# A change to a kernel

A Trainium2 kernel in Tile for eight cores. Each change is traced through the code before it is run; then its result is given, and at the end why.

## The inputs

From the reference program:

~~~python
D_MODEL = 2048
BATCH = 1
SEQ = 1024
DEPTH = 1
CHUNK = 64
MIX_WIDTH = D_MODEL
ATT_WIDTH = MIX_WIDTH // 2
HG_WIDTH = MIX_WIDTH - ATT_WIDTH
ATT_HEAD_DIM = 128
ATT_HEADS = ATT_WIDTH // ATT_HEAD_DIM
ATT_LEFT_CHUNKS = 8
ATT_BAND = ATT_LEFT_CHUNKS + 1
MAX_REL = 128
HG_EXPAND = 128
HG_HEADS = HG_WIDTH // HG_EXPAND
HG_KDIM = HG_EXPAND
HG_FDIM = HG_HEADS * HG_KDIM
HG_VDIM = HG_WIDTH // HG_HEADS
IN_SPLITS = (ATT_WIDTH, ATT_WIDTH, ATT_WIDTH, ATT_WIDTH, HG_FDIM, HG_FDIM, HG_WIDTH, HG_WIDTH)
IN_COLS = sum(IN_SPLITS)
EPS = 1e-6
kernel_name = "hymba_chunkattn_hgrn2_adaln_block"
_drawn_inputs = setup_float32
def setup_float32(seed: int = 0) -> dict:
    key = jax.random.key(0)
    ks = jax.random.split(key, 16)
    D = D_MODEL
    f32 = jnp.float32
    nrm = lambda k, s: jax.random.normal(k, s, f32)
    return {
        "x": nrm(ks[0], (BATCH, SEQ, D)),
        "c": nrm(ks[1], (BATCH, D)),
        "norm_g": 1.0 + 0.1 * nrm(ks[2], (DEPTH, D)),
        "w_ada": nrm(ks[3], (DEPTH, D, 3 * D)) * D ** -0.5,
        "b_ada": 0.01 * nrm(ks[4], (DEPTH, 3 * D)),
        "w_in": nrm(ks[5], (DEPTH, D, IN_COLS)) * D ** -0.5,
        "q_norm_g": 1.0 + 0.1 * nrm(ks[6], (DEPTH, ATT_HEAD_DIM)),
        "k_norm_g": 1.0 + 0.1 * nrm(ks[7], (DEPTH, ATT_HEAD_DIM)),
        "rel_bias": 0.5 * nrm(ks[8], (DEPTH, ATT_HEADS, 2 * MAX_REL + 1)),
        "lower_bounds": nrm(ks[9], (DEPTH + 1, HG_FDIM)),
        "hg_norm_g": 1.0 + 0.1 * nrm(ks[10], (DEPTH, HG_VDIM)),
        "w_out": nrm(ks[11], (DEPTH, MIX_WIDTH, D)) * MIX_WIDTH ** -0.5,
    }
def setup_float32(seed=0):
    import zlib
    import numpy as np
    out = dict(_drawn_inputs(seed))
    spreads = {}
    factors = {'b_ada': 5.985, 'q_norm_g': 8.0, 'k_norm_g': 8.0, 'rel_bias': 3.522, 'lower_bounds': 2.916}
    for name, (base, spread) in spreads.items():
        noise = np.random.default_rng([zlib.crc32(name.encode()), seed]).standard_normal(out[name].shape)
        drawn = base * np.exp(spread * noise) if base else spread * noise
        out[name] = __import__('jax').numpy.asarray(drawn.astype(out[name].dtype))
    for name, factor in factors.items():
        out[name] = (out[name] * factor).astype(out[name].dtype)
    return out
def setup_inputs():
    return {k: jnp.asarray(v).astype(jnp.bfloat16) for k, v in setup_float32(0).items()}
~~~

## The kernel

This version passes the check below. Parts that the changes do not touch are left out, as marked.

~~~python
import numpy as np
from concourse import bass, mybir
from concourse.libnrt import PhysicalAddress, get_dma_mask_from_physical, logical_to_physical_core_id
AF = mybir.ActivationFunctionType
ALU = mybir.AluOpType
BF = mybir.dt.bfloat16
F32 = mybir.dt.float32
U8 = mybir.dt.uint8
# ... lines 9 to 20 stand in the diff
    for l in range(5):
        h = 1 << l
        t = np.array([c for c in range(128) if (c // h) % 2 == 1])[None, :]
        ok = (s // (2 * h) == t // (2 * h)) & ((s // h) % 2 == 0)
        m[:, l] = np.tile(ok.astype(np.uint8), (1, 4))
    return m.reshape(128, 5 * 256)
def kernel(tc, ins, outs):
    import ml_dtypes
    nc = tc.nc
    out = outs[0]
    x = ins["x"][0]
    w_in = ins["w_in"][0]
    w_ada = ins["w_ada"][0]
    w_out = ins["w_out"][0]
    groups = [list(range(8))]
    SYNC = mybir.DependencyInfo(mybir.DependencyClass.Sync, mybir.DependencyReason.DATA)
    mask_dram = nc.inline_tensor(_level_masks(), name="lvl_masks")
    ident_dram = nc.inline_tensor(np.eye(128).astype(ml_dtypes.bfloat16), name="ident_c")
    fscr = nc.dram_tensor("bias_scr", [768], BF, kind="Internal")
    ET = mybir.EngineType
    def dep(inst, on, kind=SYNC):
        tc.add_manual_dep(inst.ins, on.ins.name, kind, reason="load behind this instruction")
    def store(cc, sem, dst, src, t0, n):
        flat = dst[:].rearrange("p r n c -> p r (n c)")
        for arm in tc.SwitchCoreId([ET.Pool, ET.SP], n=256):
# ... lines 46 to 49 left out
            masks = [get_dma_mask_from_physical(p, phys[0]) for p in phys]
            if rank:
                cc.remote_dma(flat[:, rank], src[:].rearrange("p n c -> p (n c)"), remote_sem=sem, pid=to.pnc, routing_id=to.rid, dma_engine_mask=masks[rank])
            else:
                cc.wait_entry_barrier(synchronizes=[flat])
                cc.wait_inc(sem, sum(m.bit_count() for m in masks[1:]), acquire=[flat])
                view = out[0].rearrange("(t p) (r c) -> p r t c", p=128, r=8)[:, :, t0:t0 + n, :]
                nc.sync.dma_start(out=view[:, 0], in_=src[:])
                for u in range(n):
                    nc.sync.dma_start(out=view[:, 1:8, u], in_=dst[:, 1:8, u])
# ... lines 60 to 238 stand in the diff
            nc.vector.tensor_scalar(lbt[:, 1:2], lbt[:, 0:1], -0.25, 0.25, op0=ALU.mult, op1=ALU.add)
            nc.vector.tensor_scalar(lbt[:, 2:3], lbt[:, 0:1], 0.25, 0.75, op0=ALU.mult, op1=ALU.add)
# ... lines 241 to 281 stand in the diff
                for c in range(4):
                    nc.tensor.matmul(G[:, c, :], lhsT=d["kb"][:, c * 128:(c + 1) * 128], rhs=d["qb"][:, c * 128:(c + 1) * 128], start=True, stop=True)
                nc.vector.tensor_tensor(d["At"][:], G[:], ident[:].unsqueeze(1).to_broadcast([128, 4, 128]), op=ALU.mult)
            def level(s, l):
                d = H[s]
                q, P, kk, At, Sf = d["q"], d["P"], d["kk"], d["At"], d["Sf"]
                h = 1 << l
                m = HT // (2 * h)
                X = wp.tile([128, HT], BF, name="X", bufs=3)
                nc.gpsimd.tensor_tensor(g4(X, h)[:, :, 0, :], g4(kk, h)[:, :, 0, :], g4(Sf, h)[:, :, 0, :], op=ALU.mult)
                nc.vector.tensor_tensor(g4(X, h)[:, :, 1, :], g4(q, h)[:, :, 1, :], g4(P, h)[:, :, 1, :], op=ALU.mult)
                nc.gpsimd.tensor_tensor(g4(Sf, h)[:, :, 0, :], g4(Sf, h)[:, :, 0, :], g4(P, h)[:, :, 1, h - 1:h].to_broadcast([128, m, h]), op=ALU.mult)
                nc.vector.tensor_tensor(g4(P, h)[:, :, 1, :], g4(P, h)[:, :, 1, :], g4(P, h)[:, :, 0, h - 1:h].to_broadcast([128, m, h]), op=ALU.mult)
                G = pw([128, 4, 64])
                for c in range(4):
                    cs = slice(c * 64 // h, (c + 1) * 64 // h)
                    nc.tensor.matmul(G[:, c, :], lhsT=X[:, c * 128:(c + 1) * 128], rhs=g4(X, h)[:, cs, 1, :], start=True, stop=True)
# ... lines 299 to 307 left out
            def finish(s):
# ... lines 309 to 312 left out
                pool_last.append(nc.gpsimd.tensor_tensor(kS[:], d["kk"][:], d["Sf"][:], op=ALU.mult))
# ... lines 314 to 318 left out
            vi = bp.tile([128, 8, 2, 128], BF, name="vi")
            def state(s):
# ... lines 321 to 324 left out
                S = wp.tile([128, 4, 128], F32, name="S", tag="Sf")
                d["S"], d["Sb"] = S, wp.tile([128, 4, 128], BF, name="Sb")
# ... lines 327 to 331 left out
                        nc.vector.scalar_tensor_tensor(S[:, c, :], prev, d["P"][:, c * 128 + 127:c * 128 + 128], pd[:, c, :], op0=ALU.mult, op1=ALU.add)
# ... lines 333 to 338 left out
            norm_last = []
            def rstd(sq):
# ... lines 341 to 343 left out
                nc.scalar.activation(r[:], p[:], AF.Ln, bias=epst[:], scale=1.0 / 128)
                norm_last.append(nc.scalar.activation(r[:], r[:], AF.Exp, scale=-0.5))
                return r
            def hg_out(s):
                d = H[s]
                po = pw([128, 4, 128])
                for c in range(4):
                    inter = d["Sb"][:, c - 1, :] if c else (H[0]["Sb"][:, 3, :] if s else None)
                    nc.tensor.matmul(po[:, c, :], lhsT=vi[:, 4 * s + c, 1, :], rhs=d["At"][:, c, :], start=True, stop=inter is None)
                    if inter is not None:
                        nc.tensor.matmul(po[:, c, :], lhsT=inter, rhs=d["qP"][:, c * 128:(c + 1) * 128], start=False, stop=True)
                d["po"] = po[:].rearrange("p c t -> p (c t)")
                d["sq"] = sumsq(d["po"])
            def hg_norm(s):
                d = H[s]
                r = rstd(d["sq"])
                d["on"] = on = wp.tile([128, HT], F32, name="on")
                nc.vector.scalar_tensor_tensor(on[:], d["po"], ogf[:], r[:], op0=ALU.mult, op1=ALU.mult)
# ... lines 362 to 368 stand in the diff
                j0 = max(0, i_ - 4)
                nk = i_ + 1 - j0
                W = nk * 128
                d["j0"], d["nk"] = j0, nk
                sc = psc.tile([128, 1024], F32, name="sc")
                lq = qT[:, s, c * 128:(c + 1) * 128]
                nc.tensor.matmul(sc[:, 0:min(W, 512)], lhsT=lq, rhs=kTf[:, j0 * 128:j0 * 128 + min(W, 512)], start=True, stop=True)
                if W > 512:
                    nc.tensor.matmul(sc[:, 512:W], lhsT=lq, rhs=kTf[:, j0 * 128 + 512:j0 * 128 + W], start=True, stop=True)
                sb = wp.tile([128, 640], F32, name="sb")
                mx = wp.tile([128, 1], F32, name="mx")
                nc.vector.tensor_tensor_reduce(out=sb[:, 0:W], in0=sc[:, 0:W], in1=bias[:, 640 - W:640], scale=1.0, scalar=-3.0e38, op0=ALU.add, op1=ALU.max, accum_out=mx[:])
                nc.vector.tensor_scalar(mx[:], mx[:], -1.0, None, op0=ALU.mult)
                d["Pm"] = Pm = wp.tile([128, 640], BF, name="Pm", tag="Pm", bufs=3)
                sm = wp.tile([128, 1], F32, name="sm")
                nc.scalar.activation(Pm[:, 0:W], sb[:, 0:W], AF.Exp, bias=mx[:], accum_out=sm[:])
                nc.vector.reciprocal(sm[:], sm[:])
                nc.vector.tensor_scalar(Pm[:, 0:W], Pm[:, 0:W], sm[:], None, op0=ALU.mult)
            def probsT(i_):
                d = A[i_]
                nk = d["nk"]
                pt = pw([128, 5, 128], BF)
                for j in range(nk):
                    nc.tensor.transpose(pt[:, j, :], d["Pm"][:, j * 128:(j + 1) * 128], ident[:])
                d["PT"] = PT = wp.tile([128, 5, 128], BF, name="PT")
                if i_ % 2:
                    nc.vector.tensor_copy(PT[:, 0:nk, :], pt[:, 0:nk, :])
                else:
# ... lines 397 to 402 stand in the diff
                nc.scalar.copy(att[s][:, c, :], pa[:])
            plan = []
            def pump():
                for f in (plan.pop(0) if plan else ()):
                    f()
            def proj(j, s):
                p = pj([128, HT])
                for k in range(16):
                    nc.tensor.matmul(p[:], lhsT=w_sb[:, TS[j], k, :], rhs=rhs(k, s), start=(k == 0), stop=(k == 15))
# ... lines 412 to 428 stand in the diff
            def qk_norm(j, s):
                p, sq = qk[j, s]
                r = rstd(sq)
# ... lines 432 to 444 stand in the diff
            def use_gate():
                pg = pw([128, 256])
                for i in range(2):
                    nc.tensor.matmul(pg[:], lhsT=ones[:], rhs=gd[:, i, :, :].rearrange("p i c -> p (i c)"), start=(i == 0), stop=(i == 1))
                gate = cp.tile([128, 256], F32, name="gate")
# ... lines 450 to 487 stand in the diff
        og = [op.tile([128, 8, n, 256], BF, name=f"og{g}") for g, (t0, n) in enumerate(OUT_GROUPS)]
        with tc.collective(replica_groups=groups, shared_outs=[t[:] for t in og], sems=len(og)) as cc:
            osend = [bp.tile([128, n, 256], BF, name=f"osend{g}") for g, (t0, n) in enumerate(OUT_GROUPS)]
            pos = [None] * len(og)
            def part(g, src, kb_):
                tile0, n = OUT_GROUPS[g]
                if kb_:
                    pos[g] = pj([128, n, 256])
                for u in range(n):
                    s, t0 = (tile0 + u) // 4, (tile0 + u) % 4 * 128
                    for r in range(8):
                        nc.tensor.matmul(pos[g][:, u, :], lhsT=src[s][:, r, t0:t0 + 128], rhs=wo[:, kb_ + r, :], start=(kb_ == 8 and u == 0 and r == 0), stop=(kb_ == 0 and u == n - 1 and r == 7))
            def emit(g):
                t0, n = OUT_GROUPS[g]
                nc.vector.tensor_tensor(osend[g][:], pos[g][:], xr[:, t0:t0 + n, :], op=ALU.add)
                store(cc, cc.sems[g], og[g], osend[g], t0, n)
            for kind, g in (("h", 0), ("a", 0), ("h", 1), ("a", 1), ("h", 2), ("a", 2), ("h", 3), ("a", 3), ("h", 4), ("a", 4)):
                if kind == "h":
                    part(g, mixh, 8)
                else:
# ... lines 508 to 514 stand in the diff
~~~

## The check

Each version is built for the chip and then run in the instruction-level simulator with its race detector on. The run must end, and the outputs must be finite and agree with the reference within bounds. A version can fail by a data race, a semaphore race, a deadlock, NaN or inf, wrong values, a read of memory that it has not written, or a refusal by the build. The simulator fills memory that was never written with NaN and refuses most reads of bytes that still belong to an earlier tile. Tile gives a tile its slot at its first write; tiles of one tag take their slots in the order in which the code first writes them, while other ready work may be reordered; a deadlock over slots is found when the kernel is built.

## Change 1, to the kernel above

~~~diff
--- before.py
+++ after.py
@@ -9,12 +9,13 @@
 ALLC = ("core_a", "core_b", "hbm")
 EPS = 1e-6
 NEG = -1.0e30
-PIECES = (1, 1, 2, 4, 4, 4)
+PIECES = (1, 1, 2, 2, 2, 2, 2, 2, 2)
+KS = 10
 HT = 512
-WARM = 7
+WARM = 2
 OUT_GROUPS = ((0, 2), (2, 2), (4, 2), (6, 1), (7, 1))
 def input_shard_spec():
-    return {"rel_bias": (None, ALLC, None), "lower_bounds": (None, ALLC)}
+    return {"rel_bias": (None, ALLC, None), "lower_bounds": (None, ALLC), "w_ada": (None, ALLC, None), "c": (None, ALLC)}
 def _level_masks():
     m = np.zeros((128, 5, 2 * HT // 4), np.uint8)
     s = np.arange(128)[:, None]
@@ -60,179 +61,274 @@
     with (
         tc.sbuf_pool(name="const", bufs=1) as cp,
         tc.sbuf_pool(name="big", bufs=1) as bp,
-        tc.psum_pool(name="pj", bufs=3) as pjp,
+        tc.psum_pool(name="pj", bufs=3, reuse_waits="tile") as pjp,
+        tc.psum_pool(name="pw", bufs=3, reuse_waits="tile") as pwp,
+        tc.psum_pool(name="psc", bufs=1, reuse_waits="tile") as psc,
     ):
         def pj(shape, dt=F32):
             return pjp.tile(shape, dt, name="pj", tag="pj")
+        def pw(shape, dt=F32):
+            return pwp.tile(shape, dt, name="pw", tag="pw")
         hpool = tc.sbuf_pool(name="hpool", bufs=1, side="right")
         hp = hpool.__enter__()
         spool = tc.sbuf_pool(name="start", bufs=1)
         sp = spool.__enter__()
-        spsum = tc.psum_pool(name="pstart", bufs=1)
-        spp = spsum.__enter__()
         pid = nc.sync.partition_id()
-        modg = bp.tile([128, 8, 4], F32, name="modg")
-        hs = [sp.tile([128, n, 128], BF, name=f"hs{i}") for i, n in enumerate(PIECES)]
+        pidv = nc.vector.partition_id()
+        modg = [bp.tile([128, 8, 16], F32, name=f"modg{j}") for j in range(3)]
         hg = [hp.tile([128, 8, n, 128], BF, name=f"hg{i}") for i, n in enumerate(PIECES)]
         mixh = [bp.tile([128, 8, HT], BF, name=f"mixh{s}") for s in range(2)]
         mixa = [bp.tile([128, 8, HT], BF, name=f"mixa{s}") for s in range(2)]
         NP = len(PIECES)
         x_sb = sp.tile([128, 2048], BF, name="x_sb")
-        prm = cp.tile([24, 128], BF, name="prm")
+        xn = sp.tile([128, 16, 128], BF, name="xn")
+        prm = cp.tile([66, 128], BF, name="prm")
         prm2 = cp.tile([5, 128], BF, name="prm2")
         ident = cp.tile([128, 128], BF, name="ident")
         rb = cp.tile([1, 257], BF, name="rb")
-        wss = sp.tile([128, 16, 2, 256], BF, name="wss")
+        wm = [sp.tile([128, 2, 2048], BF, name=f"wm{j}") for j in range(2)]
+        ws = sp.tile([128, 3, KS, 128], BF, name="ws")
         w_sb = bp.tile([128, 6, 16, 128], BF, name="w_sb")
         w_vi = bp.tile([128, 16, 2, 128], BF, name="w_vi")
         masks = cp.tile([128, 5, 256], U8, name="masks")
-        wg = bp.tile([128, 16, 256], BF, name="wg")
+        wg = bp.tile([128, 2, 2048], BF, name="wg")
         wo = bp.tile([128, 16, 256], BF, name="wo")
         xr = bp.tile([128, 8, 256], BF, name="xr")
-        wav = w_ada.rearrange("(k p) (j r c) -> p k j r c", p=128, j=3, r=8)
+        wav = w_ada.rearrange("(k p) (j c) -> p k j c", p=128, j=3)
         wiv = w_in.rearrange("(k p) (j r s) -> p k j r s", p=128, j=8, r=8)
-        TS = {4: 0, 5: 1, 0: 2, 1: 3, 3: 4, 7: 5}
+        TS = {5: 0, 4: 1, 1: 2, 0: 3, 3: 4, 7: 5}
+        PA = (5, 4, 1)
         KT = [(hg[i], u) for i, n in enumerate(PIECES) for u in range(n)]
         def load_w(j, k0, k1):
             ks = slice(k0, k1)
             dst = w_vi[:, ks, 0 if j == 2 else 1, :] if j in (2, 6) else w_sb[:, TS[j], ks, :]
             return nc.sync.dma_start(out=dst, in_=wiv[:, ks, j, bass.ds(pid, 1), :].rearrange("p k r s -> p k (r s)"))
+        def rhs(k, s):
+            t, u = KT[k]
+            return t[:, 4 * s:4 * s + 4, u, :]
+        def lhs(k, r):
+            t, u = KT[k]
+            return t[:, r, u, :]
         with tc.collective(
             replica_groups=groups,
-            shared_outs=[t[:] for t in (modg, *hg, *mixh, *mixa)],
-            sems=1 + NP + 4,
+            shared_outs=[t[:] for t in (*modg, *hg, *mixh, *mixa)],
+            sems=3 + NP + 4,
         ) as cc:
             sems = list(cc.sems)
-            def gather(dst, src, pat):
+            def gather(dst, src, pat, on=None):
                 sem = sems.pop()
                 inc = cc.remote_dma_broadcast_einops(dst, src, remote_sem=sem, repeat=pat)
                 trig = cc.last_trigger
+                if on is not None:
+                    dep(trig, on)
                 cc.wait_inc(sem, inc, acquire=[dst])
                 return trig
-            with tc.manual_schedule(engines={ET.PE, ET.DVE, ET.Activation, ET.SP, ET.Pool}):
-                nc.scalar.preload_act_table_set("exp_and_others")
-                nc.sync.dma_start(out=x_sb[:], in_=x[bass.ds(pid * 128, 128), :])
-                nc.scalar.dma_start(out=ident[:], in_=ident_dram[:, :])
-                nc.scalar.dma_start(out=prm[0:16, :], in_=ins["c"].rearrange("o (a p) -> (o a) p", p=128))
-                for k0, k1 in ((0, 8), (8, 12), (12, 16)):
-                    for j in range(2):
-                        nc.sync.dma_start(out=wss[:, k0:k1, j, :],
-                                          in_=wav[:, k0:k1, j, bass.ds(pid, 1), :].rearrange("p k r c -> p k (r c)"))
-                    if k0 == 0:
-                        nc.sync.dma_start(out=prm[16:22, :], in_=ins["b_ada"].rearrange("o (j r s p) -> o j r s p", j=3, r=8, s=2)[:, :, bass.ds(pid, 1), :, :].rearrange("o j r s p -> j (o r s) p"))
-                        nc.sync.dma_start(out=prm[22:24, :], in_=ins["norm_g"].rearrange("o (r s p) -> o r s p", r=8, s=2)[:, bass.ds(pid, 1), :, :].rearrange("o r s p -> (o r s) p"))
-                for k0, j in ((0, 4), (0, 5), (4, 4), (4, 5), (8, 4)):
-                    load_w(j, k0, k0 + 4)
-                ones = cp.tile([128, 128], BF, name="ones")
-                nc.vector.memset(ones[:], 1.0)
-                epst = cp.tile([128, 1], F32, name="epst")
-                nc.vector.memset(epst[:], EPS)
-                mhalf = cp.tile([128, 1], F32, name="mhalf")
-                nc.vector.memset(mhalf[:], -0.5)
-                misc = spp.tile([128, 512], F32, name="misc")
-                xt = [spp.tile([128, 4, 128], F32, name=f"xt{i}") for i in range(4)]
-                thc = cp.tile([128, 16], F32, name="thc")
-                xsq = sp.tile([128, 2, 1024], BF, name="xsq")
-                ssx = cp.tile([128, 2], F32, name="ssx")
-                nc.scalar.activation(xsq[:, 0, :], x_sb[:, 0:1024], AF.Square, accum_out=ssx[:, 0:1])
-                nc.vector.tensor_tensor_reduce(out=xsq[:, 1, :], in0=x_sb[:, 1024:2048], in1=x_sb[:, 1024:2048], scale=1.0, scalar=0.0, op0=ALU.mult, op1=ALU.add, accum_out=ssx[:, 1:2])
-                rsx = cp.tile([128, 1], F32, name="rsx")
-                nc.vector.tensor_tensor(rsx[:], ssx[:, 0:1], ssx[:, 1:2], op=ALU.add)
-                nc.vector.tensor_scalar(rsx[:], rsx[:], 1.0 / 2048, EPS, op0=ALU.mult, op1=ALU.add)
-                nc.gpsimd.tensor_tensor(rsx[:], rsx[:], mhalf[:], op=ALU.pow)
-                dhi = cp.tile([128, 128], BF, name="dhi")
-                dlo = cp.tile([128, 128], BF, name="dlo")
-                nc.vector.tensor_scalar(dhi[:], ident[:], rsx[:], None, op0=ALU.mult)
-                nc.vector.scalar_tensor_tensor(dlo[:], ident[:], rsx[:], dhi[:], op0=ALU.mult, op1=ALU.subtract)
-                for a in range(16):
+            start = tc.manual_schedule(engines={ET.PE, ET.DVE, ET.Activation, ET.SP, ET.Pool})
+            start.__enter__()
+            nc.scalar.preload_act_table_set("exp_and_others")
+            nc.scalar.dma_start(out=wm[1][:, :, 0:512], in_=wav[:, :, 1, 0:512])
+            nc.scalar.dma_start(out=ident[:], in_=ident_dram[:, :])
+            nc.scalar.dma_start(out=prm[0:2, :], in_=ins["c"].rearrange("o (a p) -> (o a) p", p=128))
+            nc.scalar.dma_start(out=prm[2:50, :], in_=ins["b_ada"].rearrange("o (a p) -> (o a) p", p=128))
+            nc.scalar.dma_start(out=prm[50:66, :], in_=ins["norm_g"].rearrange("o (a p) -> (o a) p", p=128))
+            for i in range(2):
+                nc.sync.dma_start(out=x_sb[:, i * 1024:(i + 1) * 1024], in_=x[bass.ds(pid * 128, 128), i * 1024:(i + 1) * 1024])
+            nc.sync.dma_start(out=wm[1][:, :, 512:1024], in_=wav[:, :, 1, 512:1024])
+            nc.sync.dma_start(out=wm[1][:, :, 1024:2048], in_=wav[:, :, 1, 1024:2048])
+            for j in PA:
+                load_w(j, 0, 2)
+            ones = cp.tile([128, 128], BF, name="ones")
+            nc.vector.memset(ones[:], 1.0)
+            epst = cp.tile([128, 1], F32, name="epst")
+            nc.vector.memset(epst[:], EPS)
+            onef = cp.tile([128, 1], F32, name="onef")
+            nc.vector.memset(onef[:], 1.0)
+            mhalf = cp.tile([128, 1], F32, name="mhalf")
+            nc.vector.memset(mhalf[:], -0.5)
+            xt = [pw([128, 4, 128]) for _ in range(3)]
+            sct = psc.tile([128, 1024], F32, name="sc")
+            xt.append(sct[:, 0:512].rearrange("p (a t) -> p a t", a=4))
+            misc = sct[:, 512:1024]
+            pprm = misc[:, 256:320].bitcast(BF)
+            nc.tensor.transpose(pprm[:, 0:66], prm[0:66, :], ident[0:66, 0:66])
+            prT = cp.tile([128, 66], F32, name="prT")
+            nc.vector.tensor_copy(prT[:], pprm[:, 0:66])
+            thc = cp.tile([128, 2], F32, name="thc")
+            nc.scalar.activation(thc[:], prT[:, 0:2], AF.Tanh, scale=0.5)
+            cact = cp.tile([128, 2], BF, name="cact")
+            nc.vector.scalar_tensor_tensor(cact[:], thc[:], 1.0, prT[:, 0:2], op0=ALU.add, op1=ALU.mult)
+            b8 = cp.tile([128, 48], F32, name="b8")
+            nc.vector.tensor_scalar(b8[:], prT[:, 2:50], 0.125, None, op0=ALU.mult)
+            nc.vector.tensor_scalar(b8[:, 16:32], b8[:, 16:32], 0.125, None, op0=ALU.add)
+            def mod_gemv(w, pm, f0, f1):
+                for f in range(f0, f1):
+                    for k in range(2):
+                        nc.tensor.matmul(pm[:, f:f + 1], lhsT=w[:, k, f * 128:(f + 1) * 128], rhs=cact[:, k:k + 1], start=(f == 0 and k == 0), stop=(f == 15 and k == 1))
+            def mod_send(pm, j):
+                m = cp.tile([128, 16], F32, name=f"msend{j}")
+                return m, nc.vector.scalar_tensor_tensor(m[:], pm, 0.5, b8[:, 16 * j:16 * j + 16], op0=ALU.mult, op1=ALU.add)
+            def mod_sum(j):
+                m = cp.tile([128, 16], F32, name=f"mod{j}")
+                nc.vector.tensor_reduce(out=m[:], in_=modg[j][:].rearrange("p r f -> p f r"), axis=mybir.AxisListType.X, op=ALU.add)
+                return m
+            xsq = sp.tile([128, 2048], BF, name="xsq")
+            ssx = cp.tile([128, 3], F32, name="ssx")
+            nc.scalar.activation(xsq[:, 0:1024], x_sb[:, 0:1024], AF.Square, scale=float(2048 ** -0.5), accum_out=ssx[:, 0:1])
+            nc.vector.tensor_tensor_reduce(out=xsq[:, 1024:1536], in0=x_sb[:, 1024:1536], in1=x_sb[:, 1024:1536], scale=1.0 / 2048, scalar=EPS, op0=ALU.mult, op1=ALU.add, accum_out=ssx[:, 1:2])
+            nc.scalar.activation(xsq[:, 1536:2048], x_sb[:, 1536:2048], AF.Square, scale=float(2048 ** -0.5), accum_out=ssx[:, 2:3])
+            rsx = cp.tile([128, 1], F32, name="rsx")
+            nc.vector.scalar_tensor_tensor(rsx[:], ssx[:, 0:1], ssx[:, 1:2], ssx[:, 2:3], op0=ALU.add, op1=ALU.add)
+            nc.gpsimd.tensor_tensor(rsx[:], rsx[:], mhalf[:], op=ALU.pow)
+            dhi = cp.tile([128, 128], BF, name="dhi")
+            dlo = cp.tile([128, 128], BF, name="dlo")
+            nc.vector.tensor_scalar(dhi[:], ident[:], rsx[:], None, op0=ALU.mult)
+            nc.vector.scalar_tensor_tensor(dlo[:], ident[:], rsx[:], dhi[:], op0=ALU.mult, op1=ALU.subtract)
+            def turn(a0, a1):
+                for a in range(a0, a1):
                     for i, d in enumerate((dhi, dlo)):
                         nc.tensor.matmul(xt[a % 2 + a // 8 * 2][:, a // 2 % 4, :], lhsT=x_sb[:, a * 128:(a + 1) * 128], rhs=d[:], start=(i == 0), stop=(i == 1))
-                pprm = misc[:, 256:288].bitcast(BF)
-                nc.tensor.transpose(pprm[:, 0:24], prm[0:24, :], ident[0:24, 0:24])
-                prT = cp.tile([128, 24], F32, name="prT")
-                nc.vector.tensor_copy(prT[:], pprm[:, 0:24])
-                nc.scalar.activation(thc[:], prT[:, 0:16], AF.Tanh, scale=0.5)
-                cact = cp.tile([128, 16], BF, name="cact")
-                nc.vector.scalar_tensor_tensor(cact[:], thc[:], 1.0, prT[:, 0:16], op0=ALU.add, op1=ALU.mult)
-                pm = misc[:, 0:4]
-                for k in range(16):
-                    for i in range(4):
-                        nc.tensor.matmul(pm[:, i:i + 1], lhsT=wss[:, k, i // 2, (i % 2) * 128:(i % 2) * 128 + 128], rhs=cact[:, k:k + 1], start=(k == 0 and i == 0), stop=(k == 15 and i == 3))
-                msend = cp.tile([128, 4], F32, name="msend")
-                nc.vector.scalar_tensor_tensor(msend[:], pm, 0.5, prT[:, 16:20], op0=ALU.mult, op1=ALU.add)
-                msend_i = nc.vector.scalar_tensor_tensor(msend[:, 2:4], msend[:, 2:4], 1.0, prT[:, 22:24], op0=ALU.add, op1=ALU.mult)
-                gather(modg[:], msend[:], "R p f -> S p R f")
-                dep(load_w(5, 8, 12), msend_i)
-                for i in range(WARM):
-                    nc.tensor.matmul(misc[:], lhsT=x_sb[:, 0:128], rhs=x_sb[:, 0:512], start=True, stop=True)
-                trig = []
-                a = 0
-                for i, n in enumerate(PIECES):
-                    for u in range(n):
-                        sc_, sh_ = modg[:, a // 2, 2 + a % 2:3 + a % 2], modg[:, a // 2, a % 2:a % 2 + 1]
-                        src = xt[a % 2 + a // 8 * 2][:, a // 2 % 4, :]
-                        if a % 2 == 0:
-                            nc.vector.tensor_scalar(hs[i][:, u, :], src, sc_, sh_, op0=ALU.mult, op1=ALU.add)
-                        else:
-                            nc.scalar.activation(hs[i][:, u, :], src, AF.Identity, bias=sh_, scale=sc_)
-                        a += 1
-                    trig.append(gather(hg[i][:], hs[i][:], "R p a t -> S p R a t"))
-                for j in (4, 5):
-                    dep(load_w(j, 12, 16), trig[0])
-                dep(nc.sync.dma_start(out=prm2[3:5, :], in_=ins["lower_bounds"][:, :]), trig[1])
-                nc.sync.dma_start(out=prm2[0:1, :], in_=ins["q_norm_g"][:, :])
-                nc.sync.dma_start(out=prm2[1:2, :], in_=ins["k_norm_g"][:, :])
-                nc.sync.dma_start(out=prm2[2:3, :], in_=ins["hg_norm_g"][:, :])
-                dep(nc.sync.dma_start(out=rb[:], in_=ins["rel_bias"].rearrange("o h n -> (o h) n")), trig[1])
-                for k0 in (0, 8):
-                    for j in (2, 6):
-                        dep(load_w(j, k0, k0 + 8), trig[2])
-                dep(nc.sync.dma_start(out=masks[:], in_=mask_dram[:, :].rearrange("p (l f) -> p l f", l=5)), trig[-1])
-                for j in (1, 0):
-                    for k0 in (0, 8):
-                        load_w(j, k0, k0 + 8)
-                for j in (7, 3):
-                    for k0 in (0, 8):
-                        load_w(j, k0, k0 + 8)
-                nc.sync.dma_start(out=wg[:], in_=wav[:, :, 2, bass.ds(pid, 1), :].rearrange("p k r c -> p k (r c)"))
-                nc.sync.dma_start(out=wo[:], in_=w_out.rearrange("(k p) (r c) -> p k r c", p=128, r=8)[:, :, bass.ds(pid, 1), :].rearrange("p k r c -> p k (r c)"))
-                nc.sync.dma_start(out=xr[:], in_=x.rearrange("(tb p) (r c) -> p tb r c", p=128, r=8)[:, :, bass.ds(pid, 1), :].rearrange("p tb r c -> p tb (r c)"))
-            spsum.__exit__(None, None, None)
-            spool.__exit__(None, None, None)
-            wpool = tc.sbuf_pool(name="work", bufs=2, reuse_waits="tile")
-            wp = wpool.__enter__()
-            wpsum = tc.psum_pool(name="pw", bufs=3, reuse_waits="tile")
-            pwp = wpsum.__enter__()
-            spsum2 = tc.psum_pool(name="psc", bufs=1, reuse_waits="tile")
-            psc = spsum2.__enter__()
-            def pw(shape, dt=F32):
-                return pwp.tile(shape, dt, name="pw", tag="pw")
-            def rhs(k, s):
-                t, u = KT[k]
-                return t[:, 4 * s:4 * s + 4, u, :]
-            def lhs(k, r):
-                t, u = KT[k]
-                return t[:, r, u, :]
-            def g4(t, h):
-                return t[:].rearrange("p (m w h) -> p m w h", w=2, h=h)
-            order = tc.manual_schedule(engines={ET.PE})
-            order.__enter__()
+            def evac(a, n=1):
+                src = xt[a % 2 + a // 8 * 2][:, a // 2 % 4:a // 2 % 4 + n, :]
+                dst = xn[:, a:a + 2 * n - 1:2, :]
+                if a % 2 == 0:
+                    nc.vector.tensor_copy(dst, src)
+                else:
+                    nc.scalar.copy(dst, src)
+            pm1 = misc[:, 0:16]
+            mod_gemv(wm[1], pm1, 0, 4)
+            turn(0, 4)
+            mod_gemv(wm[1], pm1, 4, 16)
+            turn(4, 16)
+            evac(0)
+            evac(1)
+            evac(2)
+            evac(3)
+            piece0 = [sum(PIECES[:i]) for i in range(NP + 1)]
+            def send_x(i, on=None):
+                return gather(hg[i][:], xn[:, piece0[i]:piece0[i + 1], :], "R p a t -> S p R a t", on)
+            send_x(0)
+            msend, msend_i = mod_send(pm1, 1)
+            gather(modg[1][:], msend[:], "R p f -> S p R f")
+            send_x(1)
+            send_x(2)
+            for a, n in ((4, 2), (5, 2), (8, 2), (9, 2), (12, 2), (13, 2)):
+                evac(a, n)
+            for i, (k0, k1) in enumerate(((2, 4), (4, 6))):
+                for j in PA:
+                    ld = load_w(j, k0, k1)
+                    if i == 0 and j == PA[0]:
+                        dep(ld, msend_i)
+            for i in range(WARM):
+                nc.tensor.matmul(misc[:], lhsT=x_sb[:, 0:128], rhs=x_sb[:, 0:512], start=True, stop=True)
+            sc_ = mod_sum(1)
+            nc.vector.tensor_tensor(sc_[:], sc_[:], prT[:, 50:66], op=ALU.mult)
+            for k in range(KS):
+                nc.vector.tensor_scalar(ws[:, :, k, :], w_sb[:, 0:3, k, :], sc_[:, k:k + 1], None, op0=ALU.mult)
             pf = [pj([128, HT]) for _ in range(2)]
             pq = [pj([128, HT]), pw([128, HT])]
-            for k in range(16):
-                if k == 14:
-                    pp2 = pw([128, 8], BF)
+            pk = [pw([128, HT]) for _ in range(2)]
+            PAD = ((5, pf), (4, pq), (1, pk))
+            bcol = cp.tile([128, 3], F32, name="bcol")
+            bhalf = cp.tile([128, 2], F32, name="bhalf")
+            def modulate(k):
+                t, u = KT[k]
+                v = t[:, :, u, :]
+                if k % 2 == 0:
+                    nc.vector.tensor_scalar(v, v, sc_[:, k:k + 1], sh_[:, k:k + 1], op0=ALU.mult, op1=ALU.add)
+                else:
+                    nc.scalar.activation(v, v, AF.Identity, bias=sh_[:, k:k + 1], scale=sc_[:, k:k + 1])
+            def mm_k(i, k):
+                j, dst = PAD[i]
+                w = ws[:, i, k, :] if k < KS else w_sb[:, i, k, :]
+                return [nc.tensor.matmul(dst[s][:], lhsT=w, rhs=rhs(k, s), start=(k == 0), stop=(k == 15)) for s in range(2)]
+            def after(insts, on):
+                dep(insts[0], on)
+            LATE = 14
+            for k in range(LATE):
+                M = mm_k(0, k)[0]
+                for i in (1, 2):
+                    mm_k(i, k)
+                if k == 0:
+                    send_x(3, M)
+                    after([load_w(j, 6, 8) for j in PA], M)
+                if k == 1:
+                    send_x(4, M)
+                    dep(nc.sync.dma_start(out=wm[0][:, :, 0:1024], in_=wav[:, :, 0, 0:1024]), M)
+                    nc.sync.dma_start(out=wm[0][:, :, 1024:2048], in_=wav[:, :, 0, 1024:2048])
+                if k == 2:
+                    after([load_w(j, 8, 10) for j in PA], M)
+                if k == 3:
+                    send_x(5, M)
+                    after([load_w(j, 10, 12) for j in PA], M)
+                if k == 5:
+                    send_x(6, M)
+                    after([load_w(j, 12, 14) for j in PA], M)
+                if k == 6:
+                    pm0 = misc[:, 16:32]
+                    mod_gemv(wm[0], pm0, 0, 16)
+                    msend0, _ = mod_send(pm0, 0)
+                    gather(modg[0][:], msend0[:], "R p f -> S p R f")
+                if k == 7:
+                    send_x(7, M)
+                    after([load_w(j, 14, 16) for j in PA], M)
+                    dep(nc.sync.dma_start(out=prm2[3:5, :], in_=ins["lower_bounds"][:, :]), M)
+                    nc.sync.dma_start(out=prm2[0:1, :], in_=ins["q_norm_g"][:, :])
+                    nc.sync.dma_start(out=prm2[1:2, :], in_=ins["k_norm_g"][:, :])
+                    nc.sync.dma_start(out=prm2[2:3, :], in_=ins["hg_norm_g"][:, :])
+                    nc.sync.dma_start(out=rb[:], in_=ins["rel_bias"].rearrange("o h n -> (o h) n"))
+                if k == KS - 1:
+                    last_x = send_x(8, M)
+                    for k0 in (0, 8):
+                        for j in (2, 6):
+                            ld = load_w(j, k0, k0 + 8)
+                            if k0 == 0 and j == 2:
+                                dep(ld, M)
+                    frow = cp.tile([1, 768], BF, name="frow")
+                    nc.gpsimd.tensor_copy(frow[:, 0:256], rb[:, 1:257])
+                    nc.gpsimd.tensor_copy(frow[:, 256:768], rb[:, 256:257].to_broadcast([1, 512]))
+                    nc.sync.dma_start(out=fscr[:].unsqueeze(0), in_=frow[:])
+                    brev = sp.tile([128, 640], BF, name="brev")
+                    nc.sync.dma_start(out=brev[:], in_=bass.AP(fscr, 0, [[1, 128], [1, 640]]))
+                    bias = cp.tile([128, 640], BF, name="bias")
+                    nc.gpsimd.tensor_copy(bias[:], brev[:, ::-1])
+                    nc.gpsimd.memset(bias[64:128, 0:64], NEG)
+                    nc.gpsimd.memset(bias[0:64, 576:640], NEG)
+                    sh_ = mod_sum(0)
+                    shb = cp.tile([128, 16], BF, name="shb")
+                    nc.vector.tensor_copy(shb[:], sh_[:])
+                    for a in range(KS, 12):
+                        modulate(a)
+                    for a in range(KS):
+                        modulate(a)
+                if k == KS:
+                    for i in range(3):
+                        for a in range(KS):
+                            nc.tensor.matmul(misc[:, 32 + i:33 + i], lhsT=w_sb[:, i, a, :], rhs=shb[:, a:a + 1], start=(i == 0 and a == 0), stop=(i == 2 and a == KS - 1))
+                    nc.vector.tensor_copy(bcol[:], misc[:, 32:35])
+                    nc.vector.tensor_scalar(bhalf[:], bcol[:, 0:2], 0.5, None, op0=ALU.mult)
+                if k in (11, 13):
+                    for a in (k + 1, k + 2):
+                        modulate(a)
+                if k == 11:
+                    pp2 = misc[:, 384:392].bitcast(BF)
                     nc.tensor.transpose(pp2[:, 0:5], prm2[0:5, :], ident[0:5, 0:5])
-                for j, dst in ((5, pf), (4, pq)):
-                    for s in range(2):
-                        nc.tensor.matmul(dst[s][:], lhsT=w_sb[:, TS[j], k, :], rhs=rhs(k, s), start=(k == 0), stop=(k == 15))
+            dep(nc.sync.dma_start(out=masks[:], in_=mask_dram[:, :].rearrange("p (l f) -> p l f", l=5)), M)
+            for j in (0, 7, 3):
+                for k0 in (0, 8):
+                    load_w(j, k0, k0 + 8)
+            nc.sync.dma_start(out=wg[:], in_=wav[:, :, 2, :])
+            nc.sync.dma_start(out=wo[:], in_=w_out.rearrange("(k p) (r c) -> p k r c", p=128, r=8)[:, :, bass.ds(pid, 1), :].rearrange("p k r c -> p k (r c)"))
+            nc.sync.dma_start(out=xr[:], in_=x.rearrange("(tb p) (r c) -> p tb r c", p=128, r=8)[:, :, bass.ds(pid, 1), :].rearrange("p tb r c -> p tb (r c)"))
+            for i in range(3):
+                for k in range(LATE, 16):
+                    mm_k(i, k)
             prT2 = cp.tile([128, 5], F32, name="prT2")
             nc.vector.tensor_copy(prT2[:], pp2[:, 0:5])
             qgf = cp.tile([128, 1], F32, name="qgf")
             nc.vector.tensor_scalar(qgf[:], prT2[:, 0:1], float(128 ** -0.5), None, op0=ALU.mult)
             kgf = prT2[:, 1:2]
             ogf = cp.tile([128, 1], F32, name="ogf")
-            nc.vector.tensor_scalar(ogf[:], prT2[:, 2:3], 0.5, None, op0=ALU.mult)
+            nc.vector.tensor_copy(ogf[:], prT2[:, 2:3])
             lbt = cp.tile([128, 4], F32, name="lbt")
             nc.vector.tensor_tensor(lbt[:, 0:1], prT2[:, 3:4], prT2[:, 4:5], op=ALU.subtract)
             nc.scalar.activation(lbt[:, 0:1], lbt[:, 0:1], AF.Tanh, scale=0.5)
@@ -241,41 +337,40 @@
             nc.vector.tensor_scalar(lbt[:, 3:4], lbt[:, 1:2], 0.5, None, op0=ALU.mult)
             lbn = cp.tile([128, 1], F32, name="lbn")
             nc.vector.tensor_scalar(lbn[:], lbt[:, 1:2], -0.5, None, op0=ALU.mult)
+            start.__exit__(None, None, None)
+            order = tc.manual_schedule(engines={ET.PE})
+            order.__enter__()
+            spool.__exit__(None, None, None)
+            wpool = tc.sbuf_pool(name="work", bufs=2, reuse_waits="tile")
+            wp = wpool.__enter__()
+            def g4(t, h):
+                return t[:].rearrange("p (m w h) -> p m w h", w=2, h=h)
             H = []
             for s in range(2):
                 t2 = wp.tile([128, HT], F32, name="t2", tag="t2")
-                nc.scalar.activation(t2[:], pf[s][:], AF.Tanh, scale=0.5)
+                nc.scalar.activation(t2[:], pf[s][:], AF.Tanh, bias=bhalf[:, 0:1], scale=0.5)
                 P = wp.tile([128, HT], F32, name="P")
                 nc.vector.tensor_scalar(P[:], t2[:], lbt[:, 1:2], lbt[:, 2:3], op0=ALU.mult, op1=ALU.add)
                 kk = wp.tile([128, HT], F32, name="kk")
                 nc.vector.tensor_scalar(kk[:], t2[:], lbn[:], lbt[:, 3:4], op0=ALU.mult, op1=ALU.add)
-                t1 = wp.tile([128, HT], F32, name="t1", tag="t1")
-                nc.scalar.activation(t1[:], pq[s][:], AF.Tanh, scale=0.5)
-                q = wp.tile([128, HT], F32, name="q")
-                nc.vector.scalar_tensor_tensor(q[:], t1[:], 1.0, pq[s][:], op0=ALU.add, op1=ALU.mult)
-                qb = wp.tile([128, HT], BF, name="qb")
                 kb = wp.tile([128, HT], BF, name="kb")
                 nc.scalar.copy(kb[:], kk[:])
+                Sf = wp.tile([128, HT], F32, name="Sf", tag="Sf")
+                nc.gpsimd.memset(Sf[:], 1.0)
+                H.append(dict(P=P, kk=kk, kb=kb, Sf=Sf))
+            for s in range(2):
+                t1 = wp.tile([128, HT], F32, name="t1", tag="t1")
+                gate_last = nc.scalar.activation(t1[:], pq[s][:], AF.Tanh, bias=bhalf[:, 1:2], scale=0.5)
+                q = wp.tile([128, HT], F32, name="q")
+                nc.vector.tensor_scalar(q[:], pq[s][:], bcol[:, 1:2], None, op0=ALU.add)
+                nc.vector.scalar_tensor_tensor(q[:], t1[:], 1.0, q[:], op0=ALU.add, op1=ALU.mult)
+                qb = wp.tile([128, HT], BF, name="qb")
                 nc.scalar.copy(qb[:], q[:])
-                At = wp.tile([128, 4, 128], BF, name="At")
-                Sf = wp.tile([128, HT], F32, name="Sf", tag="Sf")
-                with tc.issue_after(trig[-1].ins):
-                    nc.gpsimd.memset(Sf[:], 1.0)
-                H.append(dict(q=q, P=P, kk=kk, qb=qb, kb=kb, At=At, Sf=Sf))
-            frow = cp.tile([1, 768], BF, name="frow")
-            with tc.issue_after(trig[-1].ins):
-                nc.gpsimd.tensor_copy(frow[:, 0:256], rb[:, 1:257])
-                nc.gpsimd.tensor_copy(frow[:, 256:768], rb[:, 256:257].to_broadcast([1, 512]))
-            nc.sync.dma_start(out=fscr[:].unsqueeze(0), in_=frow[:])
-            brev = wp.tile([128, 640], BF, name="brev", tag="Pm", bufs=3)
-            nc.sync.dma_start(out=brev[:], in_=bass.AP(fscr, 0, [[1, 128], [1, 640]]))
-            bias = cp.tile([128, 640], BF, name="bias")
+                H[s].update(q=q, qb=qb, At=wp.tile([128, 4, 128], BF, name="At"))
+            kraw = [wp.tile([128, HT], F32, name="kraw", tag="att") for s in range(2)]
+            for s in range(2):
+                nc.scalar.activation(kraw[s][:], pk[s][:], AF.Identity, bias=bcol[:, 2:3])
             pool_last = []
-            def bias_prep():
-                with tc.issue_after(pool_last[-1].ins):
-                    nc.gpsimd.tensor_copy(bias[:], brev[:, ::-1])
-                    nc.gpsimd.memset(bias[64:128, 0:64], NEG)
-                    nc.gpsimd.memset(bias[0:64, 576:640], NEG)
             def diag(s):
                 d = H[s]
                 G = pw([128, 4, 128])
@@ -362,7 +457,7 @@
             kT = bp.tile([128, 2, HT], BF, name="kT")
             qT = bp.tile([128, 2, HT], BF, name="qT")
             kTf = kT[:].rearrange("p s t -> p (s t)")
-            att = [wp.tile([128, 4, 128], F32, name="att") for _ in range(2)]
+            att = []
             A = [dict() for _ in range(8)]
             def scores(i_):
                 d, (s, c) = A[i_], divmod(i_, 4)
@@ -397,6 +492,8 @@
                     nc.scalar.copy(PT[:, 0:nk, :], pt[:, 0:nk, :])
             def values(i_):
                 d, (s, c) = A[i_], divmod(i_, 4)
+                if c == 0:
+                    att.append(wp.tile([128, 4, 128], F32, name="att", tag="att"))
                 pa = pw([128, 128])
                 for j in range(d["nk"]):
                     nc.tensor.matmul(pa[:], lhsT=vi[:, d["j0"] + j, 0, :], rhs=d["PT"][:, j, :], start=(j == 0), stop=(j == d["nk"] - 1))
@@ -412,17 +509,9 @@
                     if k % 4 == 3:
                         pump()
                 return p
-            from functools import partial as F
-            lv = [[F(level, s, l) for s in range(2)] for l in range(7)]
-            plan = [[], [], [F(diag, 0), F(diag, 1)], lv[0], lv[1], lv[2], lv[3], lv[4]]
-            for tp in range(4):
-                p = pj([128, 2, 256])
-                for u in range(2):
-                    for k in range(16):
-                        nc.tensor.matmul(p[:, u, :], lhsT=lhs(k, 2 * tp + u), rhs=w_vi[:, k, :, :].rearrange("p j c -> p (j c)"), start=(k == 0), stop=(k == 15))
-                    if u == 1:
-                        nc.scalar.copy(vi[:, 2 * tp:2 * tp + 2, :, :].rearrange("p u j c -> p u (j c)"), p[:])
-                    pump()
+            def preload_ln():
+                with tc.issue_after(gate_last.ins):
+                    nc.scalar.preload_act_table_set("natural_log_exp_and_others")
             qk = {}
             def qk_sq(j, s, p):
                 qk[j, s] = (p, sumsq(p[:]))
@@ -432,13 +521,15 @@
                 dst, g = (kT, kgf) if j == 1 else (qT, qgf[:])
                 nc.vector.scalar_tensor_tensor(dst[:, s, :], p[:], g, r[:], op0=ALU.mult, op1=ALU.mult)
             gd = wp.tile([128, 2, 2, 128], BF, name="gd", bufs=1)
+            def send_gate():
+                pg = pw([128, 16])
+                mod_gemv(wg, pg, 0, 16)
+                msend2, _ = mod_send(pg[:], 2)
+                gather(modg[2][:], msend2[:], "R p f -> S p R f")
             def make_gate():
-                pg = pw([128, 512])
-                for i in range(2):
-                    for k in range(16):
-                        nc.tensor.matmul(pg[:, 256 + i:257 + i], lhsT=wg[:, k, i * 128:(i + 1) * 128], rhs=cact[:, k:k + 1], start=(k == 0), stop=(k == 15))
+                gsum = mod_sum(2)
                 gcol = cp.tile([128, 2], F32, name="gcol")
-                nc.vector.scalar_tensor_tensor(gcol[:], pg[:, 256:258], 0.5, prT[:, 20:22], op0=ALU.mult, op1=ALU.add)
+                nc.vector.tensor_copy(gcol[:], gsum[:, bass.ds(pidv * 2, 2)])
                 for i in range(2):
                     nc.vector.tensor_scalar(gd[:, 0, i, :], ident[:], gcol[:, i:i + 1], None, op0=ALU.mult)
                     nc.vector.scalar_tensor_tensor(gd[:, 1, i, :], ident[:], gcol[:, i:i + 1], gd[:, 0, i, :], op0=ALU.mult, op1=ALU.subtract)
@@ -450,38 +541,52 @@
                 nc.scalar.copy(gate[:], pg[:])
                 for k in range(0, 16, 4):
                     nc.gpsimd.tensor_tensor(wo[:, k:k + 4, :], wo[:, k:k + 4, :], gate[:].unsqueeze(1).to_broadcast([128, 4, 256]), op=ALU.mult)
-            def preload_ln():
-                tc.keep_in_program_order(nc.scalar.preload_act_table_set("natural_log_exp_and_others"))
-            plan = [
-                [F(lv[5][0])], [F(lv[5][1])], [F(lv[6][0])], [F(lv[6][1])],
-                [F(finish, 0), preload_ln], [F(finish, 1), F(qk_norm, 1, 0)], [bias_prep], [F(state, 0)],
-                [F(state, 1)], [F(qk_norm, 0, 0), F(hg_out, 0)], [make_gate], [F(hg_norm, 0), F(hg_out, 1)],
-                [F(scores, 0), use_gate], [F(hg_norm, 1), F(qk_norm, 1, 1)], [F(scores, 1)], [F(probsT, 0)],
-                [F(scores, 2), F(values, 0)], [F(qk_norm, 0, 1), F(probsT, 1)], [F(scores, 3), F(values, 1)], [F(probsT, 2)],
-                [F(scores, 4), F(values, 2)], [F(probsT, 3)], [F(scores, 5), F(values, 3)], [F(probsT, 4)],
-                [F(scores, 6), F(values, 4)], [F(probsT, 5)], [F(scores, 7), F(values, 5)], [F(probsT, 6)],
-                [F(values, 6)], [F(probsT, 7)], [F(values, 7)], [],
-            ]
-            for s in range(2):
-                for j in (1, 0):
-                    qk_sq(j, s, proj(j, s))
+            from functools import partial as F
+            lv = [[F(level, s, l) for s in range(2)] for l in range(7)]
+            plan = [[preload_ln, F(qk_sq, 1, 0, kraw[0]), F(qk_sq, 1, 1, kraw[1])], [F(diag, 0), F(diag, 1)], lv[0], [F(qk_norm, 1, 0)] + lv[1], [F(qk_norm, 1, 1)] + lv[2], lv[3], lv[4], []]
+            for tp in range(4):
+                p = pj([128, 2, 256])
+                for u in range(2):
+                    for k in range(16):
+                        nc.tensor.matmul(p[:, u, :], lhsT=lhs(k, 2 * tp + u), rhs=w_vi[:, k, :, :].rearrange("p j c -> p (j c)"), start=(k == 0), stop=(k == 15))
+                    if u == 1:
+                        nc.scalar.copy(vi[:, 2 * tp:2 * tp + 2, :, :].rearrange("p u j c -> p u (j c)"), p[:])
+                    pump()
             def zgate(j, s):
                 p = proj(j, s)
                 t1 = wp.tile([128, HT], F32, name="t1", tag="t1")
-                with tc.issue_after(norm_last[-1].ins):
-                    nc.scalar.activation(t1[:], p[:], AF.Tanh, scale=0.5)
+                nc.scalar.activation(t1[:], p[:], AF.Exp, scale=-1.0)
+                nc.gpsimd.tensor_scalar(t1[:], t1[:], 1.0e30, None, op0=ALU.min)
+                nc.scalar.activation(t1[:], t1[:], AF.Ln, bias=onef[:])
+                nc.scalar.activation(t1[:], t1[:], AF.Exp, scale=-1.0)
                 z = wp.tile([128, HT], F32, name="t2", tag="t2")
-                nc.vector.scalar_tensor_tensor(z[:], t1[:], 1.0, p[:], op0=ALU.add, op1=ALU.mult)
+                nc.vector.tensor_tensor(z[:], t1[:], p[:], op=ALU.mult)
                 return z
+            def mix_h(s):
+                m = wp.tile([128, HT], BF, name="mh", tag="m")
+                nc.vector.tensor_tensor(m[:], H[s]["on"][:], Z[7, s][:], op=ALU.mult)
+                gather(mixh[s][:], m[:], "R p t -> S p R t")
+            def mix_a(s):
+                m = wp.tile([128, HT], BF, name="ma", tag="m")
+                nc.vector.tensor_tensor(m[:], att[s][:].rearrange("p c t -> p (c t)"), Z[3, s][:], op=ALU.mult)
+                gather(mixa[s][:], m[:], "R p t -> S p R t")
+            Z = {}
+            plan = [
+                [F(lv[5][0])], [F(lv[5][1])], [F(lv[6][0])], [F(lv[6][1])],
+                [F(finish, 0)], [F(finish, 1), F(qk_norm, 0, 0)], [F(state, 0), send_gate], [F(state, 1), F(scores, 0)],
+                [F(hg_out, 0)], [F(probsT, 0), F(scores, 1)], [F(hg_norm, 0), F(values, 0), make_gate], [F(hg_out, 1), F(probsT, 1)],
+                [F(scores, 2), F(values, 1), use_gate], [F(hg_norm, 1), F(qk_norm, 0, 1)], [F(probsT, 2), F(scores, 3)], [F(values, 2)],
+                [F(probsT, 3), F(scores, 4)], [F(values, 3)], [F(mix_a, 0), F(probsT, 4), F(scores, 5)], [F(values, 4)],
+                [F(probsT, 5), F(scores, 6)], [F(values, 5)], [F(probsT, 6), F(scores, 7)], [F(values, 6), F(probsT, 7)],
+            ]
             for s in range(2):
-                z = zgate(7, s)
-                m = wp.tile([128, HT], BF, name="mh", tag="m")
-                nc.vector.tensor_tensor(m[:], H[s]["on"][:], z[:], op=ALU.mult)
-                gather(mixh[s][:], m[:], "R p t -> S p R t")
-                z = zgate(3, s)
-                m = wp.tile([128, HT], BF, name="ma", tag="m")
-                nc.vector.scalar_tensor_tensor(m[:], att[s][:].rearrange("p c t -> p (c t)"), 0.5, z[:], op0=ALU.mult, op1=ALU.mult)
-                gather(mixa[s][:], m[:], "R p t -> S p R t")
+                qk_sq(0, s, proj(0, s))
+            for s in range(2):
+                Z[7, s] = zgate(7, s)
+                mix_h(s)
+                Z[3, s] = zgate(3, s)
+            values(7)
+            mix_a(1)
         hpool.__exit__(None, None, None)
         opool = tc.sbuf_pool(name="opool", bufs=1, side="right")
         op = opool.__enter__()
@@ -508,7 +613,5 @@
                     part(g, mixa, 0)
                     emit(g)
             order.__exit__(None, None, None)
-            spsum2.__exit__(None, None, None)
-            wpsum.__exit__(None, None, None)
         opool.__exit__(None, None, None)
         wpool.__exit__(None, None, None)
~~~

### Trace

1. The hunks, in order.
 - Constants: `PIECES` becomes nine entries, `KS = 10`, `WARM = 2`; `w_ada` and `c` become row shards.
 - Start section: PSUM pools `pj`, `pw`, `psc` open at once; `xt` and `misc` move into `pw` and `sc` slots. `modg` becomes three tiles with partial sums from each core. `xn` is sent unmodulated. New tiles are `wm`, `ws`, `prm[66]`; `TS` is renumbered.
 - Projection loop over `k`: scaled weights `ws` for `k < KS`, in-place `modulate` for the rest, loads of `w_sb` spread over the trips, bias column by matmul into `misc`.
 - Gates: `bcol`/`bhalf` biases, `kraw` under tag `att`, `att` allocated late, `send_gate`/`make_gate` through `modg[2]`.
 - `zgate` uses Exp and Ln; `plan` is redrawn; the PSUM exits at the end are dropped.

2. PSUM banks. `pj` has 3 slots of one bank, `pw` 3, and `sc` is [128,1024] fp32 = 4 KiB = 2 banks. Total 8 of 8. `xt[0..2]` take the three `pw` slots, `xt[3]` the first bank of `sc`, `misc` the second. Later `pf[0]`, `pf[1]`, `pq[0]` take `pj`, and `pq[1]`, `pk[0]`, `pk[1]` take `pw`. The `pw` reuse comes after all the `evac` calls that read `xt`, in program order. It closes.

3. Written bits in `misc`. `mod_gemv` starts only at `f == 0 and k == 0`. The Trainium skill's PSUM page says that such a matmul clears the bits of the whole bank, and that a later one without the flag overwrites where the bit is clear. For f=0: k=0 overwrites, k=1 adds. For f=1: k=0 finds a clear bit and overwrites, k=1 adds. f=15 ends the same way. Between the two halves `turn(0, 4)` writes `xt[0]` and `xt[1]`, which are other banks, so no bit of `misc` changes. `pm0` at trip 6 and `misc[:, 32:35]` at trip 10 begin with their own start, after the warm-up matmuls set every bit. Sound.

4. Pieces. Prefix sums are 0,1,2,4,6,8,10,12,14,16. `send_x(0..2)` needs `xn` 0 to 3, evacuated just before. `evac(4, 2)` reads `xt[0][:, 2:4]` and writes `xn[:, 4:7:2]`, that is 4 and 6; `evac(13, 2)` writes 13 and 15. All sixteen are written before `send_x(3)` at trip 0. The semaphores number 3 + 9 + 4 = 16, for 3 `modg`, 9 `hg`, 2 `mixh`, 2 `mixa`. Counts agree.

5. Modulation algebra. Each core sends `0.5 * pm + b8`, with `b8 = b / 8`, and 1/8 more on columns 16 to 31. Eight cores sum to b and 1 + scale. `cact` is c(1+tanh(c/2)), twice SiLU, so the 0.5 fits. Multiplying `sc_` by `prT[:, 50:66]` gives the gain. The row shard gives two blocks of 128, which matches `prm[0:2, :]` and `wav` with k of 0 and 1. Good.

6. Does each `w_sb` block exist when it is read? The printed loads before the loop, for `PA = (5, 4, 1)`, which are slots 0, 1, 2 by `TS`:
 - `load_w(j, 0, 2)`: blocks 0, 1.
 - `for i, (k0, k1) in enumerate(((2, 4), (4, 6)))`: blocks 2 to 5.
 So blocks 0 to 5 have a writer at that point. Next in program order stand:
 `for k in range(KS):`
 `nc.vector.tensor_scalar(ws[:, :, k, :], w_sb[:, 0:3, k, :], sc_[:, k:k + 1], ...)`.
 With `KS = 10` this loop reads blocks 0 to 9. Trips k=0 and k=5 read loaded bytes. Trip k=6 reads `w_sb[:, 0:3, 6, :]`.

7. Who writes blocks 6 to 9? The loads stand later: `after([load_w(j, 6, 8) for j in PA], M)` at trip 0 of the projection loop, and `load_w(j, 8, 10)` at trip 2. Other calls to `load_w` before the scaling loop: none. Could these loads still run first? They carry a dependency on `M`, a matmul of `mm_k(0, k)` that itself reads `ws[:, 0, 0, :]`. More decisively, dependencies come from the access history in traced order: the read at k=6 has no earlier writer of those bytes, so it waits for none, and the later load becomes a write after that read and must wait for it. DVE and SP are both in `manual_schedule`, which keeps the written order. The load therefore cannot precede the read on any schedule.

8. Is the scaling loop deferred, or repeated later? `ws` is written only in that one loop, and `mm_k` takes `ws[:, i, k, :] if k < KS`. Nothing rescales blocks 6 to 9 once loaded. `w_sb` is in pool `big` with bufs=1, and no earlier tile supplies these bytes with data. The twelve [128,128] blocks (3 slots, k = 6 to 9) are unwritten at the read, which the simulator fills with NaN. The finding is a read of memory never written. If it were let through, `ws` would carry NaN into `pf`, `pq` and `pk` at trips 6 to 9.

9. The remaining loop trips. Block 10 (piece 6, sent at trip 5) and block 11 are modulated at trip 9, before trips 10 and 11; 12 and 13 at trip 11; 14 and 15 at trip 13, before the final `LATE` matmuls. `mm_k(i, 9)` precedes `modulate(9)`, so the in-place change follows the raw read. `shb` and `w_sb` blocks 0 to 9 are all written by trip 10, when the bias matmuls read them. `prm2` is loaded at trip 7, before the transpose at trip 11. These close.

10. Deadlock. Every `dep` in the start section points to an instruction already traced, and the gathers come in the same order on all cores, so the printed edges are acyclic. The load at trip 0 waits for `ws` reads that wait for `modg[1]`, which waits for nothing later.

11. Later section. `pk` is copied to `kraw` under tag `att` (2 slots), read by `qk_sq` and `qk_norm`; `att` tiles are first written in `values(0)` and `values(4)`, after both `qk_norm(1, s)` in the first plan. Slot order is consistent. In `zgate` the clamp 1e30 precedes Ln, and Pool touches only SBUF `t1`. `modg[2]` is gathered in `send_gate` before `make_gate`. No earlier fault shows there.

12. Weighing. The only fault found is certain on every schedule: the scaling loop covers ten blocks, while six are loaded before it. It stands early in the code, before the first projection matmul. NaN is its consequence, but the unwritten read comes first. The forecast is a refused read of never-written memory, with NaN on the way as the nearest alternative label.

Verdict before the run: it reads memory that it has not written, or goes out of bounds (chance of passing: 3 in 100).

### Result

The version read memory that it had not written, or went out of bounds.

~~~text
concourse.bass_interp.WorkerFailure: Worker process crashed during simulation: 1 (exit code 1), 2 (exit code 1), 3 (exit code 1), 4 (exit code 1), 5 (exit code 1), 6 (exit code 1), 7 (exit code 1)
Worker 1 raised RuntimeError: Attempt to read data for sbuf tensor w_sb_144 (id: 31) accessed memory that's uninitialized
(The other workers' errors are in this exception's `raised`, and on stderr.)
~~~

## Trying a fix

Steps 6 to 8 found it: worker 1's uninitialized sbuf tensor w_sb_144 is w_sb, whose blocks 6 to 9 the scaling loop reads before their loads. Scaling them at trips 4 to 7 supplies the missing order and leaves the change's spread loads alone.

~~~diff
--- before.py
+++ after.py
@@ -223,5 +223,5 @@
             sc_ = mod_sum(1)
             nc.vector.tensor_tensor(sc_[:], sc_[:], prT[:, 50:66], op=ALU.mult)
-            for k in range(KS):
+            for k in range(6):
                 nc.vector.tensor_scalar(ws[:, :, k, :], w_sb[:, 0:3, k, :], sc_[:, k:k + 1], None, op0=ALU.mult)
             pf = [pj([128, HT]) for _ in range(2)]
@@ -249,4 +249,6 @@
                 for i in (1, 2):
                     mm_k(i, k)
+                if 4 <= k < KS - 2:
+                    nc.vector.tensor_scalar(ws[:, :, k + 2, :], w_sb[:, 0:3, k + 2, :], sc_[:, k + 2:k + 3], None, op0=ALU.mult)
                 if k == 0:
                     send_x(3, M)
~~~

Blocks 6 and 7 are loaded at trip 0, 8 and 9 at trip 2; each scaling now stands after its load and two trips before its matmul. No tile or semaphore is added. The loads wait only for earlier matmuls, so no cycle arises. The early crash hid everything after it, so a second fault in the gates, the redrawn plan or the value bounds is the main risk. Chance of passing: 77 in 100.

The patched version passed the check.

The pass confirms that blocks 6 to 9 of `w_sb` are written before they are scaled; the patched version was not run on a chip. The patch cures the fault and keeps the spread loads. It gives up one early scaling pass: the DVE work for four blocks now stands among the trips, at trip 6 ahead of `mod_send(pm0, 0)`. "The loads wait only for earlier matmuls" is too narrow: `after` makes `dep(insts[0], on)` for the first load of each three, the other two stand behind it in the written SP order, and all stand behind earlier SP loads, one of which waits for `msend_i`. All of these come earlier in the code, so its conclusion that no cycle arises holds.

## Why change 1 failed

The rule that decides comes from the code order and the stated check: a read takes its order from the writers traced before it, and a VectorE read of SBUF memory with no such writer, as here, is refused. Before the change no scaling loop stood there; the matmuls read `w_sb` directly, and the loads of all 16 blocks for j = 4 and 5 stood before them.

A chip would be harmed (not run): it would scale whatever bytes SBUF held and feed them to the matmuls of trips 6 to 9, since nothing rescales those blocks.

The trace in hindsight. The forecast of the trace was right. Steps 6 and 7 decided it. Step 3 holds: `pm0` and `misc[:, 32:35]` are safe because their own first matmul has start set and clears the bank's bits, whatever the warm-up left. Step 7 is loose where it says that the loads carry a dependency on `M` and that `M` reads `ws[:, 0, 0, :]`: `after` puts the edge on the first of the three loads, and at trip 2 `M` reads `ws[:, 0, 2, :]`; its argument from the access history needs neither. Step 9's "`mm_k(i, 9)` precedes `modulate(9)`" holds in the code. The patched version's pass settles for the simulator the doubts on `misc`, `kraw` and slot order.

To carry over. When a change spreads the loads of a tile over a later loop but still processes it in one earlier loop, compare the range that loop reads with the blocks whose loads are traced before it.
